# A change to a kernel

A Trainium2 kernel in Tile. Each change is traced through the code before it is run; then its result is given, and at the end why.

## The inputs

From the reference program:

~~~python
D_MODEL = 2048
BATCH = 1
SEQ = 256
DEPTH = 1
CHUNK = 64
NORM_EPS = 1e-6
RW_HEAD_DIM = 64
RW_WIDTH = D_MODEL // 2
RW_HEADS = RW_WIDTH // RW_HEAD_DIM
RW_DECAY_LORA = 96
RW_A_LORA = 96
RW_GATE_LORA = 256
RW_LN_EPS = 64e-5
RW_COLS = 3 * RW_WIDTH + RW_DECAY_LORA + RW_A_LORA + RW_GATE_LORA
RET_HEADS = 8
RET_QK_DIM = 128
RET_V_DIM = 256
RET_QK_WIDTH = RET_HEADS * RET_QK_DIM
RET_V_WIDTH = RET_HEADS * RET_V_DIM
RET_COLS = 2 * RET_QK_WIDTH + 2 * RET_V_WIDTH
ROPE_BASE = 10000.0
GATE_COLS = 2 * D_MODEL
IN_COLS = RW_COLS + RET_COLS + GATE_COLS
N_GROUPS = 4
EXPERTS_PER_GROUP = 8
N_EXPERTS = N_GROUPS * EXPERTS_PER_GROUP
TOP_K = 2
EXPERT_FF = 512
MOE_BLOCK = 128
kernel_name = 'hybrid_rwkv7_retention_hmoe_block'
~~~

## The kernel

This version passes the check below. Parts that the changes do not touch are left out, as marked.

~~~python
import math
import numpy as np
import concourse.bass as bass
import concourse.tile as tile
from concourse import mybir
F32 = mybir.dt.float32
F32R = mybir.dt.float32r
BF16 = mybir.dt.bfloat16
I32 = mybir.dt.int32
AF = mybir.ActivationFunctionType
ALU = mybir.AluOpType
AX = mybir.AxisListType
P = 128
D = 2048
T = 256
KT = D // P
# ... lines 17 to 21 left out
GATE0 = 3520 + 6144
LG = [math.log1p(-(2.0 ** (-5.0 - h))) for h in range(8)]
KSCALE = 128.0 ** -0.5
RING = 3
W2 = 13
W3 = 2
PIECES = ((0, 512), (512, 512), (1024, 512), (1536, 256), (1792, 256))
V_MU, V_W0, V_A0, V_KK, V_KA, V_RK, V_LG, V_LB, V_RN, V_G1, V_G2, V_G2K, V_EPS = (
    0, 28, 36, 44, 52, 60, 68, 76, 84, 100, 116, 132, 148)
NV = 152
class Pool:
    def __init__(self, tc, **kw):
        self.cm = tc.tile_pool(**kw)
        self.pool = self.cm.__enter__()
    def tile(self, *a, **k):
        return self.pool.tile(*a, **k)
    def close(self):
# ... lines 39 to 45 stand in the diff
    def mx(name):
        return ps.tile([P, 512], F32, tag="mx", name=name, bufs=2)
    def rx(name):
# ... lines 49 to 65 stand in the diff
    hl = [hp.tile([P, 4, T], F32R, name=f"hl{i}") for i in range(4)]
# ... lines 67 to 77 stand in the diff
                nc.scalar.activation(hh[i][:, k, :], xts[i][:, k, :], AF.Copy, scale=g1)
                nc.vector.scalar_tensor_tensor(hl[i][:, k, :], xts[i][:, k, :], g1, hh[i][:, k, :].bitcast(F32),
                                               op0=ALU.mult, op1=ALU.subtract)
        for k in range(4 * i, 4 * i + 4):
            sq = rw.tile([P, T], F32, tag="S", name=f"sq{k}", bufs=2) if k else acc
            nc.scalar.activation(sq, xts[i][:, k % 4, :], AF.Square)
            if k:
# ... lines 85 to 90 stand in the diff
        for tb in range(2):
            nc.tensor.matmul(ssp[:, T + 2 * tb:T + 2 * tb + 2], acc[:, tb * P:tb * P + P], ones[:, 0:2], start=True,
                             stop=True)
        nc.scalar.activation(rs, ssp[:, :T + 4], AF.Sqrt, scale=1.0 / D, bias=col(V_EPS))
# ... lines 95 to 100 stand in the diff
            wh = whl.tile([P, 1024], F32R, tag="wh", name=f"wh{cnt[0]}")
            wl = whl.tile([P, 1024], F32R, tag="wl", name=f"wl{cnt[0]}")
            cnt[0] += 1
            wh, wl = (t[:, :w.shape[1] * n].rearrange("p (k c) -> p k c", c=n) for t in (wh, wl))
            nc.scalar.activation(wh, w, AF.Copy)
            nc.vector.tensor_sub(wl, w, wh.bitcast(F32))
# ... lines 107 to 164 stand in the diff
        if min(rows) == P:
            nc.vector.tensor_mul(raw[:, :, 1:], pt, rsb)
            nc.vector.tensor_sub(out, raw[:, :, :T], raw[:, :, 1:])
        else:
            r = min(rows)
            nc.vector.tensor_mul(raw[:r, :, 1:], pt[:r], rsb[:r])
            nc.vector.tensor_sub(out[:r], raw[:r, :, :T], raw[:r, :, 1:])
        for c in range(2):
# ... lines 173 to 197 stand in the diff
    def v2(t):
        return t.rearrange("p (c t) -> p c t", t=T)
    def c4(t):
        return t.rearrange("p q (c t) -> p q c t", t=64)
    def rwkv_pre(z, r, k, v, H):
# ... lines 203 to 209 stand in the diff
        def vc(base, q):
            return col(base + 2 * z + q)
        pw, pa = v2(mx(f"pw{z}")), v2(mx(f"pa{z}"))
        for q in range(2):
# ... lines 214 to 221 stand in the diff
        for q in range(2):
# ... lines 223 to 229 stand in the diff
        for e in range(2):
            nc.vector.tensor_mul(H["pcm"][:, :, js, e], tP[:, :, :, 64].rearrange("p q c -> p c q"),
                                 bones[:, 64 * e:64 * e + 1].unsqueeze(1).to_broadcast([P, 4, 2]))
        kk, s2, nrm = tA, tB, tB
# ... lines 234 to 243 stand in the diff
                                       op1=ALU.mult)
        nc.vector.tensor_mul(ar[:, :, :, 64:], c4(r), tP[:, :, :, 1:])
        nc.vector.tensor_mul(kk, kk, tD)
        nc.vector.tensor_mul(bk[:, :, :, 0:64], c4(kk), c4(tC))
        kp = tD
        for q in range(2):
            nc.vector.tensor_scalar(kp[:, q, :], tD[:, q, :], -1.0, vc(V_KA, q), op0=ALU.add, op1=ALU.mult)
        nc.vector.scalar_tensor_tensor(kp, kp, 1.0, k, op0=ALU.add, op1=ALU.mult)
        nc.vector.tensor_mul(bk[:, :, :, 64:], c4(kp), c4(tC))
        rk = tB
# ... lines 254 to 260 stand in the diff
                for c in range(2):
                    for q in range(2):
                        nc.tensor.matmul(pg[:, c, q, :], bk[s, q, 2 * cc + c, :], ar[s, q, 2 * cc + c, :],
                                         start=True, stop=True)
# ... lines 265 to 284 stand in the diff
                 UV=rw.tile([P, 4, 8, 64], F32, tag="UV", name=f"UV{hf}"),
                 M=rw.tile([P, 4, 8, P], F32, tag="M", name=f"M{hf}"),
# ... lines 287 to 297 stand in the diff
                              M[o, :, :, o].rearrange("s c h t -> s (c h) t"))
        nc.sync.dma_start(At, scr[0])
        nc.gpsimd.memset(Tn, 0.0)
        nc.gpsimd.memset(Tn.rearrange("p a b -> p (a b)")[:, ::33], 1.0)
        for s in range(31):
            n, m = 31 - s, s + 1
            tmp = rw.tile([64, 272], F32, tag="tt", name=f"tt{hf}_{s}", bufs=1)
            tv = tmp[:, :n * m].rearrange("p (a b) -> p a b", b=m)
# ... lines 306 to 320 stand in the diff
            for u in range(16):
# ... lines 322 to 335 stand in the diff
            pz = mx(f"pz{hf}{c}")[:64].rearrange("p (h x) -> p h x", x=64)
            for j in range(4):
                if c:
                    nc.tensor.matmul(pz[:, 2 * j:2 * j + 2, :], ar[:, j, c, 0:64], S[:, j], start=True, stop=False,
                                     skip_group_check=True)
                for e in range(2):
                    h = 2 * j + e
# ... lines 343 to 352 stand in the diff
                    nc.tensor.matmul(pS[:, j], BK[:, j, c, :], UV[:, c, 2 * j:2 * j + 2, :], start=True, stop=True)
                Sn = rw.tile([P, 4, 2, 64], F32, tag="S", name=f"S{hf}{c}", bufs=2)
                pcb = pcm[:, c].unsqueeze(3).to_broadcast([P, 4, 2, 64])
                if c:
                    nc.vector.tensor_add(Sn, pS, S)
                    nc.vector.tensor_mul(Sn, Sn, pcb)
                else:
                    nc.vector.tensor_mul(Sn, pS, pcb)
            py = mx(f"pY{hf}{c}")[:, :T].rearrange("p (j t) -> p j t", t=64)
            for j in range(4):
                if c:
                    nc.tensor.matmul(py[:, j, :], S[:, j], ar[:, j, c, 64:], start=True, stop=False,
                                     skip_group_check=True)
                for e in range(2):
                    h, s = 2 * j + e, slice(64 * e, 64 * e + 64)
# ... lines 368 to 392 stand in the diff
                    nc.tensor.matmul(pgt[:, q, :], lg[:, kq, q * P:q * P + P], lo[:, 2 + kq, :], start=kq == 0,
                                     stop=kq == 1)
            nc.vector.tensor_mul(oa[z], ym, pgt)
    def rotate(pt, name):
        t = rt.tile([P, 2, T], F32, tag=name[0], name=f"r{name}", bufs=2)
        nc.vector.tensor_mul(t, pt, rsb)
        sw = rt.tile([P, 2, T], F32, tag="sw", name=f"sw{name}", bufs=1)
        nc.sync.dma_start(sw[0:64], t[64:])
        nc.sync.dma_start(sw[64:], t[0:64])
        nc.vector.tensor_mul(t, t, cossin[:, 0:1, :].to_broadcast([P, 2, T]))
        nc.vector.tensor_mul(sw, sw, cossin[:, 1:2, :].to_broadcast([P, 2, T]))
# ... lines 404 to 409 stand in the diff
            c0 = RET0 + 2048 + 1024 * hf + 512 * j
            pv = proj_tm(w_in[:, c0:c0 + 512], KT, hsrc, f"v{hf}{j}")
# ... lines 412 to 446 stand in the diff
                nc.vector.tensor_mul(g, pts[e], rsb)
                s = rt.tile([P, 2, T], F32, tag="s2", name=f"sg{h}", bufs=1)
                nc.scalar.activation(s, g, AF.Sigmoid)
                nc.vector.tensor_mul(s, g, s)
# ... lines 451 to 495 stand in the diff
            return th[:, kt % 2, :], tl[:, kt % 2, :]
        return f
    mh = {}
    for b in range(4):
        pa = proj_cm(I["w_up_a"][:, 512 * b:512 * b + 512], 8, pair_src(oah), CT4, f"ua{b}")
        for j in range(2):
            nc.vector.tensor_mul(gates["a", b, j], pa[j], gates["a", b, j])
        pb = proj_cm(I["w_up_b"][:, 512 * b:512 * b + 512], 16, pair_src(obh), CT4, f"ub{b}")
        for j in range(2):
            ga, gb = gates["a", b, j], gates["b", b, j]
            nc.vector.tensor_mul(gb, pb[j], gb)
            nc.vector.tensor_add(ga, ga, gb)
            th, tl = gtile(f"mh{b}{j}", F32R), gtile(f"ml{b}{j}", F32R)
            nc.scalar.activation(th, ga, AF.Copy)
# ... lines 510 to 515 stand in the diff
    logits = logits_of(tc, env, wr, gtile)
    nc.sync.dma_start(x1, I["x"].rearrange("(b p) c -> p b c", p=P))
    for i, (c0, n) in enumerate(PIECES):
        cs = slice(c0, c0 + n)
        pts = proj_tm(I["w_out"][:, cs], KT, pair_src(mh), f"wo{i}", n)
        for tb in range(2):
            nc.vector.tensor_add(x1[:, tb, cs], x1[:, tb, cs], pts[tb])
            nc.scalar.activation(pts[tb], x1[:, tb, cs], AF.Square, accum_out=sq[:, tb, i:i + 1])
        if not i:
            nc.scalar.activation(env["junk"], sq[:, 0, 0:1], AF.Sqrt)
        for kt in range(c0 // P, (c0 + n) // P, 2):
# ... lines 527 to 532 stand in the diff
def logits_of(tc, env, wr, gtile):
    nc = tc.nc
    ps, x1, vec, ident = env["ps"], env["x1"], env["vec"], env["ident"]
    pl = env["pl"] = [ps.tile([P, 512], F32, tag="mx", name=f"pl{tb}", bufs=2) for tb in range(2)]
    def block(kt):
        pts = [ps.tile([P, T], F32, tag="rx", name=f"pt{kt + k}", bufs=2) for k in range(2)]
        ht = gtile(f"ht{kt}")
        for k in range(2):
            for tb in range(2):
                nc.tensor.transpose(pts[k][:, tb * P:tb * P + P], x1[:, tb, (kt + k) * P:(kt + k + 1) * P], ident)
        for k in range(2):
            g = vec[:, V_G2K + kt + k:V_G2K + kt + k + 1]
            if k:
                nc.vector.tensor_scalar(ht[:, k, :], pts[k], g, None, op0=ALU.mult)
# ... lines 547 to 553 left out
def route(tc, env):
    nc = tc.nc
    mo, ps, x1, xh = env["mo"], env["ps"], env["x1"], env["h2n"]
    vec, iota, pl = env["vec"], env["iota"], env["pl"]
    def mx(name):
        return ps.tile([P, 512], F32, tag="mx", name=name, bufs=2)
    def sm(name, *shape):
        return mo.tile([P, *shape], F32, name=name)
    r2 = sm("r2", 2)
    nc.vector.tensor_reduce(r2, env["ss"], axis=AX.X, op=ALU.add)
    nc.scalar.activation(r2, r2, AF.Sqrt, scale=1.0 / D, bias=vec[:, V_EPS:V_EPS + 1])
    nc.vector.reciprocal(r2, r2)
    lg = sm("lg", 2, 36)
    for tb in range(2):
# ... lines 568 to 576 left out
        nc.vector.tensor_tensor(e, v, bc(m.unsqueeze(2), 2, n), op=ALU.is_equal)
# ... lines 578 to 580 left out
        nc.vector.tensor_tensor(e, e, bc(mn.unsqueeze(2), 2, n), op=ALU.is_equal)
# ... lines 582 to 589 left out
    before, same = (mo.tile([P, 2, 8, 8], F32, tag="hh", name=n, bufs=2) for n in ("before", "same"))
    ea, eb = bc(ei.unsqueeze(3), 2, 8, 8), bc(ei.unsqueeze(2), 2, 8, 8)
    nc.vector.tensor_tensor(before, eb, ea, op=ALU.is_gt)
    nc.vector.tensor_tensor(same, eb, ea, op=ALU.is_equal)
# ... lines 594 to 596 left out
    nc.vector.tensor_reduce(pos, before, axis=AX.X, op=ALU.add)
# ... lines 598 to 601 left out
    pr = mx("pr")[:, :2 * NE].rearrange("p (b e) -> p b e", e=NE)
# ... lines 603 to 605 left out
    rk = sm("rk", 2, NE)
    nc.vector.tensor_scalar(rk, mf, -1e4, 1e4, op0=ALU.mult, op1=ALU.add)
    nc.vector.tensor_add(rk, rk, pr)
    for i in range(4):
        ks = slice(4 * i, 4 * i + 4)
        for tb in range(2):
            nc.scalar.activation(xh[:, tb, ks, :], x1[:, tb].rearrange("p (c k) -> p k c", k=KT)[:, ks, :], AF.Copy,
                                 scale=r2[:, tb:tb + 1])
    def weights():
        gx, gw, w1, w2 = sm("gx", 2, 4), sm("gw", 2), sm("w1", 2), sm("w2", 2)
# ... lines 616 to 627 left out
        nc.vector.tensor_scalar(w1, w2, 1.0, None, op0=ALU.add)
# ... lines 629 to 637 left out
        for tb in range(2):
# ... lines 639 to 647 left out
def experts(tc, I, env, out, rk, wt, tagp, weights=None):
    nc = tc.nc
    mo, ps, x1, xh = env["mo"], env["ps"], env["x1"], env["h2n"]
    vec, ident, iota = env["vec"], env["ident"], env["iota"]
    res = None
# ... lines 653 to 658 left out
    def mx(name):
        return ps.tile([P, 512], F32, tag="mx", name=tagp + name, bufs=2)
    def rx(name):
        return ps.tile([P, 512], F32, tag="rx", name=tagp + name, bufs=2)
    def pj(name):
        return ps.tile([P, 512], F32, tag="pj", name=tagp + name, bufs=4)
# ... lines 665 to 669 left out
        pt = mx(f"ht{e}")[:, :P].rearrange("p (k s) -> p k s", s=SL)
# ... lines 671 to 679 left out
        pt = mx(f"dt{name}")[:, :T].rearrange("p (b t) -> p b t", t=P)
        for tb in range(2):
# ... lines 682 to 686 left out
    for g in range(NG):
        es = slice(4 * g, 4 * g + 4)
        last = g == NG - 1
        Dg = mo.tile([P, 2, 4, SL], F32, tag="Dg", name=f"{tagp}Dg{g}", bufs=2)
        for tb in range(2):
# ... lines 692 to 708 left out
        for e4 in range(4):
# ... lines 710 to 727 left out
            if not e4:
                if weights and not g:
                    res = weights()
# ... lines 731 to 746 left out
            for k in range(4):
                t = chunk(f"{tagp}d{e}_{k}")
                nc.sync.dma_start(t, wd[:, k, :].rearrange("p (a b) -> p a b", a=4))
                for j in range(4):
                    nc.tensor.matmul(pd[32 * j:32 * j + 32, :], hT[:, k, :], t[:, j, :], start=k == 0, stop=k == 3,
                                     skip_group_check=True)
            for j in range(4):
                dst, src = Y4[sl, 512 * j:512 * j + 512], pd[32 * j:32 * j + 32, :]
# ... lines 755 to 758 left out
            if e4 == 3 or (last and e4 == 1):
                n = SL * e4 + SL
                for tb in range(2):
                    for j in range(4):
                        cs = slice(512 * j, 512 * j + 512)
# ... lines 764 to 770 left out
    def down(i):
        c0, n = PIECES[i]
        pd = pj(f"pdL{i}")
        for q, (wd, hT) in enumerate(hL):
            t = chunk(f"{tagp}dL{i}{q}")
            nc.sync.dma_start(t[:, :, :n], wd[:, :, c0:c0 + n])
            for k in range(4):
                o = 64 * q + 32 * (k % 2)
                nc.tensor.matmul(pd[o:o + 32, :n], hT[:, k, :], t[:, k, :n], start=k < 2, stop=k > 1,
                                 skip_group_check=True)
        YL = mo.tile([P, 512], F32, tag="XE", name=f"{tagp}YL{i}", bufs=4)
# ... lines 782 to 784 left out
    for i, (c0, n) in enumerate(PIECES):
        YL, cs = nxt, slice(c0, c0 + n)
        if i + 1 < len(PIECES):
            nxt = down(i + 1)
        for tb in range(2):
# ... lines 790 to 793 left out
        for tb in range(2):
            nc.vector.tensor_mul(env["oo"][tb][:, cs], x1[:, tb, cs], env["fg"][:, cs])
    sf = mo.tile([P, 2], F32, name=f"{tagp}sf")
    nc.vector.tensor_reduce(sf, env["ss"], axis=AX.X, op=ALU.add)
    nc.scalar.activation(sf, sf, AF.Sqrt, scale=1.0 / D, bias=vec[:, V_EPS:V_EPS + 1])
    nc.vector.reciprocal(sf, sf)
    for tb in range(2):
        for h in range(2):
            cs = slice(1024 * h, 1024 * h + 1024)
            for i in range(2):
                oc = env["oo"][tb][:, 1024 * h + 512 * i:1024 * h + 512 * i + 512]
                if i:
                    nc.scalar.activation(oc, oc, AF.Copy, scale=sf[:, tb:tb + 1])
                else:
                    nc.vector.tensor_scalar(oc, oc, sf[:, tb:tb + 1], None, op0=ALU.mult)
            nc.sync.dma_start(out[tb * P:tb * P + P, cs], env["oo"][tb][:, cs])
    return res
# ... lines 811 to 825 stand in the diff
        env["x1"] = env["x1p"].tile([P, 2, D], F32, name="x1")
        env["w2"] = Pool(tc, name="w2", bufs=W2, side="left", reuse_waits="tile")
        for nm, shape in (("iota", [P, 40]), ("tri", [P, 8, 8]), ("b36", [P, 36])):
            env[nm] = env["x1p"].tile(shape, F32, name=nm)
            nc.sync.dma_start(env[nm], C[nm].to_broadcast(shape) if nm == "b36" else C[nm])
        env["lt"] = env["x1p"].tile([P, P], BF16, name="lt")
        nc.sync.dma_start(env["lt"], C["lt"])
        env["ones16"] = env["x1p"].tile([P, P], BF16, name="ones16")
        nc.vector.memset(env["ones16"], 1.0)
    env["open_moe"] = open_moe
    phase1(tc, I, C, env, dbg)
# ... lines 837 to 844 stand in the diff
    rounds = nc.values_load(nr[0:1, 0:1], min_val=0, max_val=7)
# ... lines 846 to 852 stand in the diff
    i = np.arange(P)
    c["ident"] = np.eye(P, dtype=np.float32)
    c["bones"] = np.kron(np.eye(2), np.ones((64, 64))).astype(np.float32)
    s = i[:, None] % 64
    t = i[None, :] % 64
    c["mask"] = np.where(i[None, :] < 64, s < t, s <= t).astype(np.float32)
    d0 = np.ones((P, T), np.float32)
    d0[:, ::64] = 0
    c["d0"] = d0
    half = np.float32(64)
    inv = np.float32(10000.0) ** (-np.arange(64, dtype=np.float32) / half)
    ang = (np.arange(T, dtype=np.float32)[None, :] * inv[:, None]).astype(np.float32)
# ... lines 865 to 871 stand in the diff
    return c
def pack(inputs):
    g = {k: np.asarray(v) for k, v in inputs.items()}
    def cols(a):
        return np.ascontiguousarray(a.reshape(-1, P).T)
    vec = np.zeros((P, NV), np.float32)
    mu = g["mu_shift"][0]
    vec[:, V_MU:V_MU + 24] = cols(mu[:3072])
# ... lines 880 to 882 left out
    for base, nm in ((V_W0, "rw_w0"), (V_A0, "rw_a0"), (V_KK, "rw_k_k"), (V_KA, "rw_k_a"), (V_RK, "rw_r_k"),
                     (V_LG, "rw_lnx_g"), (V_LB, "rw_lnx_b"), (V_RN, "ret_norm_g"), (V_G1, "norm1_g")):
        a = cols(g[nm][0])
        vec[:, base:base + a.shape[1]] = a
# ... lines 887 to 892 left out
    for nm in ("w_in", "rw_w2", "rw_a2", "rw_g2", "w_up_a", "w_up_b", "w_out"):
        A[nm] = np.ascontiguousarray(g[nm][0])
    for nm in ("e_gate", "e_up", "e_down"):
# ... lines 896 to 903 left out
def kernel(**inputs):
# ... lines 905 to 908 left out
    arrays, I, C = {}, {}, {}
    for src, dst, pre in ((A, I, "in_"), (Cc, C, "cst_")):
        for name, a in src.items():
            arrays[f"{pre}{name}_dram"] = a
            dst[name] = nc.dram_tensor(f"{pre}{name}_dram", a.shape, mybir.dt.from_np(a.dtype),
# ... lines 914 to 919 left out
~~~

## The check

Each version is built for the chip and then run in the instruction-level simulator with its race detector on. The run must end, and the outputs must be finite and agree with the reference within bounds. A version can fail by a data race, a semaphore race, a deadlock, NaN or inf, wrong values, a read of memory that it has not written, or a refusal by the build. The simulator fills memory that was never written with NaN and refuses most reads of bytes that still belong to an earlier tile. Tile gives a tile its slot at its first write; tiles of one tag take their slots in the order in which the code first writes them, while other ready work may be reordered; a deadlock over slots is found when the kernel is built.

## Change 1, to the kernel above

~~~diff
--- before.py
+++ after.py
@@ -39,7 +39,7 @@
         self.cm.__exit__(None, None, None)
 def phase1(tc, I, C, env, dbg):
     nc = tc.nc
-    cst, ring, ps = env["cst"], env["ring"], env["ps"]
+    cst, ps = env["cst"], env["ps"]
     vec, ident = env["vec"], env["ident"]
     def pj(name):
         return ps.tile([P, 512], F32, tag="pj", name=name, bufs=4)
@@ -49,17 +49,26 @@
         return ps.tile([P, 512], F32, tag="rx", name=name, bufs=2)
     def col(i):
         return vec[:, i:i + 1]
-    whl = Pool(tc, name="whl", bufs=2, side="right")
+    ring = Pool(tc, name="ring", bufs=5, side="right")
+    whl = Pool(tc, name="whl", bufs=3, side="right")
     op = Pool(tc, name="o", bufs=1, side="left")
     hp = Pool(tc, name="h", bufs=1, side="left")
     rt = Pool(tc, name="ret", bufs=1, side="left")
+    rl = Pool(tc, name="rl", bufs=1, side="left")
     rw = Pool(tc, name="rw", bufs=1, side="right")
-    bones, ones = rt.tile([P, P], F32, name="bones"), rt.tile([P, P], F32, name="ones")
-    nc.vector.memset(ones, 1.0)
+    bonr, oner = rt.tile([P, P], F32R, name="bonr"), rt.tile([P, P], F32R, name="oner")
+    bones, ones = bonr.bitcast(F32), oner.bitcast(F32)
+    def parts(src, pool, tag, name):
+        s = pool.tile([P, 2, src.shape[1]], F32R, tag=tag, name=f"{name}s")
+        nc.scalar.activation(s[:, 0], src, AF.Copy)
+        nc.vector.tensor_sub(s[:, 1], src, s[:, 0].bitcast(F32))
+        return s
+    def colsum(dst, w, s):
+        for i in range(2):
+            nc.tensor.matmul(dst, w, s[:, i], start=not i, stop=i == 1)
     mask = rw.tile([P, P], F32, name="mask")
     d0 = rw.tile([P, T], F32, name="d0")
     cossin = rt.tile([P, 2, 256], F32, name="cossin")
-    dist = rt.tile([P, 256], F32, name="dist")
     xt = rw.tile([P, KT, T], F32, tag="M", name="xt")
     xts = [xt[:, 4 * i:4 * i + 4, :] for i in range(4)]
     hh = [hp.tile([P, 4, T], F32R, name=f"hh{i}") for i in range(4)]
@@ -67,11 +76,11 @@
     acc = rw.tile([P, T], F32, tag="tt", name="acc")
     xq = [0]
     def load_x():
-        i = xq[0]
-        if i == 4:
+        i, odd = divmod(xq[0], 2)
+        xq[0] += 1
+        if odd or i > 3:
             return
-        xq[0] += 1
-        with tc.high_priority(6000):
+        with tc.high_priority(3000):
             nc.sync.dma_start(xts[i], I["xT"][:, 4 * i:4 * i + 4, :])
             for k in range(4):
                 g1 = col(V_G1 + 4 * i + k)
@@ -85,6 +94,9 @@
                 nc.vector.tensor_add(acc, acc, sq)
     rs = hp.tile([P, T + 4], F32, name="rs")
     rsb = rs[:, :T].unsqueeze(1).to_broadcast([P, 2, T])
+    one = rw.tile([P, P], F32, tag="raw", name="one")
+    nc.vector.memset(one, 1.0)
+    nc.vector.tensor_copy(oner, one)
     def x_stats():
         ssp = mx("ssp")
         nc.tensor.matmul(ssp[:, :T], ones, acc, start=True, stop=True)
@@ -95,6 +107,23 @@
         nc.vector.reciprocal(rs, rs)
     def hsrc(k):
         return hh[k // 4][:, k % 4, :], hl[k // 4][:, k % 4, :]
+    clock, chains = [0.0], []
+    def start(gen):
+        chains.append([gen, clock[0]])
+        return chains[-1]
+    def step(c):
+        try:
+            c[1] = max(c[1], clock[0]) + next(c[0])
+        except StopIteration:
+            chains.remove(c)
+    def tick(us):
+        clock[0] += us
+        for c in list(chains):
+            while c in chains and c[1] <= clock[0]:
+                step(c)
+    def finish(c):
+        while c in chains:
+            step(c)
     cnt = [0]
     def split(w, n):
         with tc.high_priority(3000):
@@ -107,58 +136,55 @@
         return wh, wl
     def load(src, k0, n, name, nmax=512):
         load_x()
-        w = ring.tile([P, 4, 512], F32, tag="w", name=name)
+        w = ring.tile([P, 1024], F32, tag="w", name=name)
+        w = w.rearrange("p (k c) -> p k c", c=nmax)[:, :, :n]
         with tc.high_priority(3000):
-            w = w.rearrange("p a b -> p (a b)").rearrange("p (k c) -> p k c", c=nmax)[:, :, :n]
-            ks = 2048 // nmax
-            step = ks // 2 if xq[0] == 1 else ks
-            for k in range(0, ks, step):
-                nc.sync.dma_start(w[:, k:k + step, :],
-                                  src.rearrange("(k p) c -> p k c", p=P)[:, k0 + k:k0 + k + step, :])
-        return w
+            nc.sync.dma_start(w, src.rearrange("(k p) c -> p k c", p=P)[:, k0:k0 + 1024 // nmax, :])
+        return split(w, n)
     def proj_cm(src, nkt, rhs, cts, name):
         n = max(o + w for o, w in cts)
         pts = [pj(f"{name}p{i}") for i in range((len(cts) + 1) // 2)]
-        for q in range(nkt // 4):
-            w = load(src, 4 * q, n, f"{name}w{q}")
-            for u in range(2):
-                wh, wl = split(w[:, 2 * u:2 * u + 2, :n], n)
-                for pi, pt in enumerate(pts):
-                    for k in range(2):
-                        kt = 4 * q + 2 * u + k
-                        xh, xl = rhs(kt)
-                        for c in range(2):
-                            o, cw = cts[2 * pi + c]
-                            dst = pt[:cw, c * T:(c + 1) * T]
-                            last = kt == nkt - 1
-                            nc.tensor.matmul(dst, wh[:, k, o:o + cw], xh, start=kt == 0 and c == 0, stop=False,
-                                             skip_group_check=True)
-                            nc.tensor.matmul(dst, wh[:, k, o:o + cw], xl, start=False, stop=False,
-                                             skip_group_check=True)
-                            nc.tensor.matmul(dst, wl[:, k, o:o + cw], xh, start=False, stop=last,
-                                             skip_group_check=True)
+        for q in range(nkt // 2):
+            wh, wl = load(src, 2 * q, n, f"{name}w{q}")
+            for pi, pt in enumerate(pts):
+                for k in range(2):
+                    kt = 2 * q + k
+                    xh, xl = rhs(kt)
+                    for c in range(2):
+                        o, cw = cts[2 * pi + c]
+                        dst = pt[:cw, c * T:(c + 1) * T]
+                        last = kt == nkt - 1
+                        nc.tensor.matmul(dst, wh[:, k, o:o + cw], xh, start=kt == 0 and c == 0, stop=False,
+                                         skip_group_check=True)
+                        nc.tensor.matmul(dst, wh[:, k, o:o + cw], xl, start=False, stop=False,
+                                         skip_group_check=True)
+                        nc.tensor.matmul(dst, wl[:, k, o:o + cw], xh, start=False, stop=last,
+                                         skip_group_check=True)
+                tick(0.95)
         return [p.rearrange("p (c t) -> p c t", t=T) for p in pts]
     def proj_tm(src, nkt, lhs, name, n=512):
         pts = [pj(f"{name}t{i}")[:, :n] for i in range(2)]
-        per = 2048 // n
+        per = 1024 // n
         for q in range(nkt // per):
-            w = load(src, per * q, n, f"{name}w{q}", n)
-            for u in range(2):
-                h = per // 2
-                wh, wl = split(w[:, h * u:h * u + h, :], n)
-                for tb in range(2):
-                    for k in range(h):
-                        kt = per * q + h * u + k
-                        xh, xl = lhs(kt)
-                        ts = slice(tb * P, tb * P + P)
-                        nc.tensor.matmul(pts[tb], xh[:, ts], wh[:, k, :], start=kt == 0, stop=False)
-                        nc.tensor.matmul(pts[tb], xl[:, ts], wh[:, k, :], start=False, stop=False)
-                        nc.tensor.matmul(pts[tb], xh[:, ts], wl[:, k, :], start=False, stop=kt == nkt - 1)
+            wh, wl = load(src, per * q, n, f"{name}w{q}", n)
+            for tb in range(2):
+                for k in range(per):
+                    kt = per * q + k
+                    xh, xl = lhs(kt)
+                    ts = slice(tb * P, tb * P + P)
+                    nc.tensor.matmul(pts[tb], xh[:, ts], wh[:, k, :], start=kt == 0, stop=False)
+                    nc.tensor.matmul(pts[tb], xl[:, ts], wh[:, k, :], start=False, stop=False)
+                    nc.tensor.matmul(pts[tb], xh[:, ts], wl[:, k, :], start=False, stop=kt == nkt - 1)
+                tick(0.95)
         return pts
     CT4 = [(0, 128), (128, 128), (256, 128), (384, 128)]
     w_in = I["w_in"]
     def pblock(c0, name):
         return proj_cm(w_in[:, c0:c0 + 512], KT, hsrc, CT4, name)
+    def recip(t):
+        for q in range(t.shape[1]):
+            for c in range(0, t.shape[2], P):
+                nc.vector.reciprocal(t[:, q, c:c + P], t[:, q, c:c + P])
     def shifted(pt, out, mu, rows, name):
         raw = rw.tile([P, 2, T + 1], F32, tag="raw", name=f"raw{name}", bufs=1)
         nc.gpsimd.memset(raw[:, :, 0:1], 0.0)
@@ -173,25 +199,30 @@
             r = rows[c]
             nc.vector.scalar_tensor_tensor(out[:r, c, :], out[:r, c, :], vec[:r, mu + c:mu + c + 1],
                                            raw[:r, c, 1:], op0=ALU.mult, op1=ALU.add)
-    lo = rw.tile([P, 4, T], F32, name="lo")
+    lo = rl.tile([P, 4, T], F32, name="lo")
     pts = proj_cm(w_in[:, 3072:3520], KT, hsrc, [(0, 96), (96, 96), (192, 128), (320, 128)], "lora")
     x_stats()
-    for t, src in ((mask, "mask"), (d0, "d0"), (cossin, "cossin"), (dist, "dist"), (ident, "ident"),
-                   (bones, "bones")):
+    bon = rw.tile([P, P], F32, tag="S", name="bon", bufs=2)
+    for t, src in ((mask, "mask"), (d0, "d0"), (cossin, "cossin"), (ident, "ident"),
+                   (bon, "bones")):
         nc.sync.dma_start(t, C[src])
+    nc.vector.tensor_copy(bonr, bon)
     shifted(pts[0], lo[:, 0:2, :], V_MU + 24, (96, 96), "la")
     shifted(pts[1], lo[:, 2:4, :], V_MU + 26, (P, P), "lb")
     nc.scalar.activation(lo[:96, 0, :], lo[:96, 0, :], AF.Tanh)
     nc.scalar.activation(lo[:, 2:4, :], lo[:, 2:4, :], AF.Sigmoid)
-    oa = [op.tile([P, 2, T], F32, name=f"oa{z}") for z in range(4)]
-    ob = [op.tile([P, 2, T], F32, name=f"ob{z}") for z in range(8)]
-    def rkv(hf):
+    oar = [op.tile([P, 2, T], F32R, name=f"oa{z}") for z in range(4)]
+    obr = [op.tile([P, 2, T], F32R, name=f"ob{z}") for z in range(8)]
+    oa, ob = [t.bitcast(F32) for t in oar], [t.bitcast(F32) for t in obr]
+    def rkv(hf, before=None):
         res = {}
         for i, nm in enumerate("rkv"):
             pts = pblock(i * 1024 + hf * 512, f"{nm}{hf}")
+            if nm == "v" and before:
+                finish(before)
             for j in range(2):
                 z = 2 * hf + j
-                t = rw.tile([P, 2, T], F32, tag=nm, name=f"{nm}s{z}", bufs=2)
+                t = (rl if nm == "v" else rw).tile([P, 2, T], F32, tag=nm, name=f"{nm}s{z}", bufs=2)
                 shifted(pts[j], t, V_MU + 8 * i + 2 * z, (P, P), f"{nm}{z}")
                 res[nm, z] = t
         return res
@@ -203,7 +234,7 @@
         js = slice(2 * (z % 2), 2 * (z % 2) + 2)
         hs = slice(4 * (z % 2), 4 * (z % 2) + 4)
         bk, ar, UV, M = H["bk"][:, js], H["ar"][:, js], H["UV"][:, :, hs], H["M"][:, :, hs]
-        lw = rw.tile([96, 2, 256], F32, tag="lw", name=f"lw{z}")
+        lw = rw.tile([P, 2, 256], F32, tag="lw", name=f"lw{z}")[:96]
         cs = slice(256 * z, 256 * z + 256)
         nc.sync.dma_start(lw[:, 0, :], I["rw_w2"][:, cs])
         nc.sync.dma_start(lw[:, 1, :], I["rw_a2"][:, cs])
@@ -214,8 +245,14 @@
             nc.tensor.matmul(pw[:, q, :], lw[:, 0, q * P:q * P + P], lo[:96, 0, :], start=True, stop=True)
         for q in range(2):
             nc.tensor.matmul(pa[:, q, :], lw[:, 1, q * P:q * P + P], lo[:96, 1, :], start=True, stop=True)
-        AB = rw.tile([P, 2, 2, T], F32, tag="AB", name=f"AB{z}")
-        CD = rw.tile([P, 2, 2, T], F32, tag="CD", name=f"CD{z}")
+        for q in range(2):
+            pv = mx(f"pv{z}{q}").rearrange("p (c x) -> p c x", x=P)
+            for c in range(4):
+                nc.tensor.matmul(pv[64:, c, :], v[:, q, 64 * c:64 * c + 64], ident, start=True, stop=True)
+            nc.scalar.activation(UV[64:, :, 2 * q:2 * q + 2, :],
+                                 pv[64:].rearrange("p c (e x) -> p c e x", e=2), AF.Copy)
+        AB = rl.tile([P, 2, 2, T], F32, tag="AB", name=f"AB{z}")
+        CD = rl.tile([P, 2, 2, T], F32, tag="CD", name=f"CD{z}")
         tA, tB, tC, tD = AB[:, 0], AB[:, 1], CD[:, 0], CD[:, 1]
         for q in range(2):
             nc.scalar.activation(tA[:, q, :], pw[:, q, :], AF.Sigmoid, bias=vc(V_W0, q))
@@ -223,7 +260,7 @@
             nc.scalar.activation(tD[:, q, :], pa[:, q, :], AF.Sigmoid, bias=vc(V_A0, q))
         for q in range(2):
             nc.vector.tensor_tensor_scan(tB[:, q, :], d0, tA[:, q, :], 0.0, op0=ALU.mult, op1=ALU.add)
-        tP = rw.tile([P, 2, 4, 65], F32, tag="tP", name=f"P_{z}")
+        tP = rw.tile([P, 2, 4, 65], F32, tag="raw", name=f"P_{z}")
         nc.gpsimd.memset(tP[:, :, :, 0:1], 1.0)
         nc.scalar.activation(tP[:, :, :, 1:], c4(tB), AF.Exp, scale=-EM05)
         nc.scalar.activation(tC, tB, AF.Exp, scale=EM05)
@@ -234,10 +271,12 @@
         for q in range(2):
             nc.vector.tensor_scalar(kk[:, q, :], k[:, q, :], vc(V_KK, q), None, op0=ALU.mult)
         nc.scalar.activation(s2, kk, AF.Square)
+        st = parts(s2.rearrange("p q t -> p (q t)"), rl, "TN", f"pn{z}")
+        yield 9
         pn = mx(f"pn{z}")
-        nc.tensor.matmul(pn, bones, s2.rearrange("p q t -> p (q t)"), start=True, stop=True)
+        colsum(pn, bonr, st)
         nc.vector.tensor_scalar(nrm, v2(pn), 1e-24, None, op0=ALU.max)
-        nc.vector.reciprocal(nrm, nrm)
+        recip(nrm)
         nc.scalar.activation(nrm, nrm, AF.Sqrt)
         nc.vector.tensor_mul(kk, kk, nrm)
         nc.vector.scalar_tensor_tensor(ar[:, :, :, 0:64], c4(kk), -1.0, tP[:, :, :, 0:64], op0=ALU.mult,
@@ -254,7 +293,11 @@
         for q in range(2):
             nc.vector.scalar_tensor_tensor(rk[:, q, :], r[:, q, :], vc(V_RK, q), kp[:, q, :], op0=ALU.mult,
                                            op1=ALU.mult)
+        st = parts(rk.rearrange("p q t -> p (q t)"), rl, "TN", f"pb{z}")
+        yield 17
         for cc in range(2):
+            if cc:
+                yield 2
             for e in range(2):
                 pg = mx(f"pg{z}{cc}{e}").rearrange("p (c q x) -> p c q x", c=2, q=2)
                 s = slice(64 * e, 64 * e + 64)
@@ -265,20 +308,16 @@
                 for c in range(2):
                     nc.vector.tensor_mul(M[:, 2 * cc + c, e::2, :], pg[:, c],
                                          mask.unsqueeze(1).to_broadcast([P, 2, P]))
-        for q in range(2):
-            pv = mx(f"pv{z}{q}").rearrange("p (c x) -> p c x", x=P)
-            for c in range(4):
-                nc.tensor.matmul(pv[64:, c, :], v[:, q, 64 * c:64 * c + 64], ident, start=True, stop=True)
-            nc.scalar.activation(UV[64:, :, 2 * q:2 * q + 2, :],
-                                 pv[64:].rearrange("p c (e x) -> p c e x", e=2), AF.Copy)
+        yield 1
         pb = mx(f"pb{z}")
-        nc.tensor.matmul(pb, bones, rk.rearrange("p q t -> p (q t)"), start=True, stop=True)
+        colsum(pb, bonr, st)
         nc.vector.tensor_mul(v, v2(pb), v)
         for q in range(2):
             pk = mx(f"pk{z}{q}").rearrange("p (c x) -> p c x", c=4)
             for c in range(4):
                 nc.tensor.transpose(pk[:, c, :], bk[:, q, c, :], ident)
             nc.scalar.activation(bk[:, q], pk, AF.Copy)
+        yield 1
     def rwkv_half(hf, a):
         H = dict(bk=rw.tile([P, 4, 4, P], F32, tag="bk", name=f"bk{hf}"),
                  ar=rw.tile([P, 4, 4, P], F32, tag="ar", name=f"ar{hf}"),
@@ -287,11 +326,11 @@
                  pcm=rw.tile([P, 4, 4, 2], F32, tag="pcm", name=f"pcm{hf}"))
         nc.gpsimd.memset(H["UV"][0:64], 0.0)
         for z in (2 * hf, 2 * hf + 1):
-            rwkv_pre(z, a["r", z], a["k", z], a["v", z], H)
+            yield from rwkv_pre(z, a["r", z], a["k", z], a["v", z], H)
         BK, ar, UV, M, pcm = H["bk"], H["ar"], H["UV"], H["M"], H["pcm"]
         scr = env["dram"].tile([3, 64, 32, 32], F32, tag="scr", name=f"scr{hf}")
-        At = rw.tile([64, 32, 32], F32, tag="AB", name=f"At{hf}")
-        Tn = rw.tile([64, 32, 32], F32, tag="CD", name=f"Tn{hf}")
+        At = rl.tile([64, 32, 32], F32, tag="AB", name=f"At{hf}")
+        Tn = rl.tile([64, 32, 32], F32, tag="CD", name=f"Tn{hf}")
         for sb in range(2):
             o = slice(32 * sb, 32 * sb + 32)
             nc.sync.dma_start(scr[0, 32 * sb:32 * sb + 32].rearrange("u s t -> s u t"),
@@ -306,15 +345,17 @@
             nc.vector.tensor_mul(tv, At[:, s, s + 1:].unsqueeze(2).to_broadcast([64, n, m]),
                                  Tn[:, s, :m].unsqueeze(1).to_broadcast([64, n, m]))
             nc.vector.tensor_add(Tn[:, s + 1:, :m], Tn[:, s + 1:, :m], tv)
+            yield 1.3
         nc.sync.dma_start(scr[2], Tn)
         nc.vector.tensor_copy(At, Tn.rearrange("u t s -> u s t"))
         nc.sync.dma_start(scr[1], At)
-        TN = rw.tile([P, 32, 32], F32, tag="TN", name=f"TN{hf}")
+        TN = rl.tile([P, 32, 32], F32, tag="TN", name=f"TN{hf}")
         nc.sync.dma_start(TN[0:32], scr[2, 0:32].rearrange("u t s -> t u s"))
         for sb in range(2):
             o = slice(32 * sb, 32 * sb + 32)
             nc.sync.dma_start(M[o, :, :, o].rearrange("s c h t -> s (c h) t"),
                               scr[1, 32 * sb:32 * sb + 32].rearrange("u s t -> s u t"))
+        yield 11
         for cc in range(2):
             us = slice(16 * cc, 16 * cc + 16)
             px = mx(f"px{hf}{cc}").rearrange("p (u s) -> p u s", s=32)
@@ -322,14 +363,16 @@
                 nc.tensor.matmul(px[32:64, u, :], M[0:32, 2 * cc + u // 8, u % 8, 32:64], TN[0:32, 16 * cc + u, :],
                                  start=True, stop=True)
             nc.vector.tensor_copy(TN[32:64, us], px[32:64])
+            yield 1.2
             px2 = mx(f"py{hf}{cc}").rearrange("p (u s) -> p u s", s=32)
             for u in range(16):
                 nc.tensor.matmul(px2[0:32, u, :], TN[32:64, 16 * cc + u, :],
                                  M[32:64, 2 * cc + u // 8, u % 8, 32:64], start=True, stop=True)
             nc.vector.tensor_copy(M[0:32, 2 * cc:2 * cc + 2, :, 32:64],
                                   px2[0:32].rearrange("p (c h) s -> p c h s", c=2))
-        yT = rw.tile([P, 4, T], F32, tag="AB", name=f"yT{hf}")
-        ZN = rw.tile([P, 2, 512], F32, tag="CD", name=f"ZN{hf}")
+            yield 1.2
+        yT = rl.tile([P, 4, T], F32, tag="AB", name=f"yT{hf}")
+        ZN = rl.tile([P, 2, 512], F32, tag="CD", name=f"ZN{hf}")
         Z = ZN[0:64, 0].rearrange("p (h x) -> p h x", x=64)
         S = None
         for c in range(4):
@@ -343,10 +386,12 @@
                     nc.tensor.matmul(pz[:, h, :], M[:, c, h, 0:64], UV[:, c, h, :], start=not c, stop=True,
                                      skip_group_check=True)
             nc.vector.tensor_copy(Z, pz)
+            yield 1.2
             pu = mx(f"pu{hf}{c}")[:64].rearrange("p (h x) -> p h x", x=64)
             for h in range(8):
                 nc.tensor.matmul(pu[:, h, :], M[0:64, c, h, 0:64], Z[:, h, :], start=True, stop=True)
             nc.vector.tensor_copy(UV[0:64, c], pu)
+            yield 1.2
             if c < 3:
                 pS = mx(f"pS{hf}{c}").rearrange("p (j e x) -> p j e x", j=4, x=64)
                 for j in range(4):
@@ -368,25 +413,31 @@
                     nc.tensor.matmul(py[s, j, :], UV[:, c, h, :], M[:, c, h, 64:], start=not c, stop=True,
                                      skip_group_check=True)
             nc.scalar.activation(yT[:, :, 64 * c:64 * c + 64], py, AF.Copy)
+            yield 1.2
             if c < 3:
                 S = Sn
         for z in (2 * hf, 2 * hf + 1):
-            lg = rw.tile([P, 2, 256], F32, tag="lg", name=f"lg{z}")
+            lg = rw.tile([P, 2, 256], F32, tag="lw", name=f"lg{z}")
             nc.sync.dma_start(lg, I["rw_g2"][:, 256 * z:256 * z + 256].rearrange("(k p) c -> p k c", p=P))
             ym, sd = yT[:, 2 * (z % 2):2 * (z % 2) + 2, :], v2(ZN[:, 1])
+            st = parts(ym.rearrange("p q t -> p (q t)"), rl, "TN", f"pm{z}")
+            yield 2.5
             pm = mx(f"pm{z}")
-            nc.tensor.matmul(pm, bones, ym.rearrange("p q t -> p (q t)"), start=True, stop=True)
+            colsum(pm, bonr, st)
             nc.vector.scalar_tensor_tensor(ym, v2(pm), -1.0 / 64, ym, op0=ALU.mult, op1=ALU.add)
             nc.scalar.activation(sd, ym, AF.Square)
+            st = parts(sd.rearrange("p q t -> p (q t)"), rl, "TN", f"pq{z}")
+            yield 4
             pq = mx(f"pq{z}")
-            nc.tensor.matmul(pq, bones, sd.rearrange("p q t -> p (q t)"), start=True, stop=True)
+            colsum(pq, bonr, st)
             nc.scalar.activation(sd, v2(pq), AF.Sqrt, scale=1.0 / 64, bias=col(V_EPS + 1))
-            nc.vector.reciprocal(sd, sd)
+            recip(sd)
             nc.vector.tensor_mul(ym, ym, sd)
             for q in range(2):
                 nc.vector.tensor_scalar(ym[:, q, :], ym[:, q, :], col(V_LG + 2 * z + q), col(V_LB + 2 * z + q),
                                         op0=ALU.mult, op1=ALU.add)
             nc.vector.tensor_add(ym, ym, a["v", z])
+            yield 9
             pgt = v2(mx(f"pgt{z}"))
             for q in range(2):
                 for kq in range(2):
@@ -404,6 +455,7 @@
         nc.vector.tensor_add(t, t, sw)
         return t
     def ret_qkv(hf):
+        heads = []
         qs = [rotate(p, f"q{hf}{j}") for j, p in enumerate(pblock(RET0 + 512 * hf, f"q{hf}"))]
         ks = [rotate(p, f"k{hf}{j}") for j, p in enumerate(pblock(RET0 + 1024 + 512 * hf, f"k{hf}"))]
         for j in range(2):
@@ -412,35 +464,43 @@
             vt = rt.tile([P, 2, 512], F32, tag="v", name=f"vt{hf}{j}", bufs=2)
             for tb in range(2):
                 nc.scalar.activation(vt[:, tb, :], pv[tb], AF.Copy, scale=rs[:, T + 2 * tb:T + 2 * tb + 1])
-            for e in range(2):
-                h = 4 * hf + 2 * j + e
-                Dm = rt.tile([P, T], F32, tag="sd", name=f"Dm{h}", bufs=1)
-                nc.scalar.activation(Dm, dist, AF.Exp, scale=LG[h])
-                q, k = qs[j][:, e, :], ks[j][:, e, :]
-                pS = rx(f"ps{h}")
-                nc.tensor.matmul(pS[:, 0:256], k[:, 0:P], q, start=True, stop=True)
-                nc.tensor.matmul(pS[:, 256:384], k[:, P:], q[:, P:], start=True, stop=True)
-                sc = rt.tile([P, 384], F32, tag="sc", name=f"sc{h}", bufs=1)
-                nc.vector.scalar_tensor_tensor(sc[:, 0:256], pS[:, 0:256], KSCALE, Dm, op0=ALU.mult, op1=ALU.mult)
-                nc.vector.scalar_tensor_tensor(sc[:, 256:], pS[:, 256:384], KSCALE, Dm[:, 0:P], op0=ALU.mult,
-                                               op1=ALU.mult)
-                po = rx(f"po{h}").rearrange("p (e t) -> p e t", t=T)
-                for et in range(2):
-                    cs = slice(e * 256 + et * P, e * 256 + et * P + P)
-                    nc.tensor.matmul(po[:, et, :], vt[:, 0, cs], sc[:, 0:256], start=True, stop=False)
-                    nc.tensor.matmul(po[:, et, P:], vt[:, 1, cs], sc[:, 256:], start=False, stop=True)
-                s2 = rt.tile([P, 2, T], F32, tag="s2", name=f"s2{h}", bufs=1)
-                nc.scalar.activation(s2, po, AF.Square)
-                pm = rx(f"pm{h}")
-                for et in range(2):
-                    nc.tensor.matmul(pm[:, :T], ones, s2[:, et, :], start=et == 0, stop=et == 1)
-                sd = rt.tile([P, T], F32, tag="sd", name=f"sd{h}", bufs=1)
-                nc.scalar.activation(sd, pm[:, :T], AF.Sqrt, scale=1.0 / 256, bias=col(V_EPS))
-                nc.vector.reciprocal(sd, sd)
-                nc.vector.tensor_mul(ob[h], po, sd.unsqueeze(1).to_broadcast([P, 2, T]))
-    def ret_g(hf):
+            heads.append(start(ret_heads(hf, j, qs[j], ks[j], vt)))
+        return heads
+    def ret_heads(hf, j, qt, kt, vt):
+        for e in range(2):
+            h = 4 * hf + 2 * j + e
+            Dm = rt.tile([P, T], F32, tag="Dm", name=f"Dm{h}")
+            nc.sync.dma_start(Dm, C["decay"][h])
+            yield 1.3
+            q, k = qt[:, e, :], kt[:, e, :]
+            pS = rx(f"ps{h}")
+            nc.tensor.matmul(pS[:, 0:256], k[:, 0:P], q, start=True, stop=True)
+            nc.tensor.matmul(pS[:, 256:384], k[:, P:], q[:, P:], start=True, stop=True)
+            sc = rt.tile([P, 384], F32, tag="sc", name=f"sc{h}", bufs=1)
+            nc.vector.tensor_mul(sc[:, 0:256], pS[:, 0:256], Dm)
+            nc.vector.tensor_mul(sc[:, 256:], pS[:, 256:384], Dm[:, 0:P])
+            yield 2
+            po = rx(f"po{h}").rearrange("p (e t) -> p e t", t=T)
+            for et in range(2):
+                cs = slice(e * 256 + et * P, e * 256 + et * P + P)
+                nc.tensor.matmul(po[:, et, :], vt[:, 0, cs], sc[:, 0:256], start=True, stop=False)
+                nc.tensor.matmul(po[:, et, P:], vt[:, 1, cs], sc[:, 256:], start=False, stop=True)
+            s2 = rt.tile([P, 2, T], F32, tag="s2", name=f"s2{h}", bufs=1)
+            nc.scalar.activation(s2, po, AF.Square)
+            nc.vector.tensor_add(s2[:, 0, :], s2[:, 0, :], s2[:, 1, :])
+            st = parts(s2[:, 0, :], rt, "sw", f"pr{h}")
+            yield 4
+            pm = rx(f"pm{h}")
+            colsum(pm[:, :T], oner, st)
+            sd = rt.tile([P, T], F32, tag="sd", name=f"sd{h}", bufs=1)
+            nc.scalar.activation(sd, pm[:, :T], AF.Sqrt, scale=1.0 / 256, bias=col(V_EPS))
+            recip(sd.unsqueeze(1))
+            nc.vector.tensor_mul(ob[h], po, sd.unsqueeze(1).to_broadcast([P, 2, T]))
+            yield 2
+    def ret_g(hf, heads):
         for j in range(2):
             pts = pblock(RET0 + 4096 + 1024 * hf + 512 * j, f"g{hf}{j}")
+            finish(heads[j])
             for e in range(2):
                 h = 4 * hf + 2 * j + e
                 g = rt.tile([P, 2, T], F32, tag="sw", name=f"gg{h}", bufs=1)
@@ -451,45 +511,45 @@
                 for et in range(2):
                     nc.vector.scalar_tensor_tensor(ob[h][:, et, :], ob[h][:, et, :], col(V_RN + 2 * h + et),
                                                    s[:, et, :], op0=ALU.mult, op1=ALU.mult)
-    rwkv_half(0, rkv(0))
-    ret_qkv(0)
-    ret_g(0)
-    rwkv_half(1, rkv(1))
-    ret_qkv(1)
-    ret_g(1)
+    chain = None
+    for hf in range(2):
+        chain = start(rwkv_half(hf, rkv(hf, chain)))
+        ret_g(hf, ret_qkv(hf))
+    gates = {}
+    def gate(b, mk):
+        for i, nm in enumerate("ab"):
+            pts = pblock(GATE0 + 2048 * i + 512 * b, f"gate{nm}{b}")
+            for j in range(2):
+                g = mk(f"g{nm}{b}{j}", nm)
+                nc.vector.tensor_mul(g, pts[j], rsb)
+                nc.scalar.activation(g, g, AF.Sigmoid)
+                gates[nm, b, j] = g
+    gate(0, lambda name, nm: rt.tile([P, 2, T], F32, tag="qk"["ab".index(nm)], name=name, bufs=2))
+    finish(chain)
     rw.close()
+    rl.close()
+    if dbg:
+        for z in range(4):
+            nc.sync.dma_start(dbg["oa"][:, 2 * z:2 * z + 2, :], oa[z])
+        for z in range(8):
+            nc.sync.dma_start(dbg["ob"][:, 2 * z:2 * z + 2, :], ob[z])
     gt = Pool(tc, name="gt", bufs=1, side="right", reuse_waits="tile")
     wr = gt.tile([P, KT, 36], F32, name="wr")
     nc.sync.dma_start(wr, C["wr"])
     def gtile(name, dt=F32):
         return gt.tile([P, 2, T], dt, tag="g", name=name, bufs=18)
-    gates = {}
-    for b in range(4):
-        for i, nm in enumerate("ab"):
-            pts = pblock(GATE0 + 2048 * i + 512 * b, f"gate{nm}{b}")
-            for j in range(2):
-                g = gtile(f"g{nm}{b}{j}")
-                nc.vector.tensor_mul(g, pts[j], rsb)
-                nc.scalar.activation(g, g, AF.Sigmoid)
-                gates[nm, b, j] = g
-    rt.close()
-    hp.close()
-    osp = Pool(tc, name="os", bufs=1, side="left", reuse_waits="tile")
-    def split_act(src, name, pool, mk):
+    osp = Pool(tc, name="os", bufs=1, side="right", reuse_waits="tile")
+    def split_o(src, name):
         res = []
-        for i, s in enumerate(src):
-            th, tl = mk(f"{name}h{i}"), mk(f"{name}l{i}")
-            nc.scalar.activation(th, s, AF.Copy)
-            nc.vector.tensor_sub(tl, s, th.bitcast(F32))
-            res.append((th, tl))
+        for i, t in enumerate(src):
+            th, f = osp.tile([P, 2, T], F32R, name=f"{name}{i}"), t.bitcast(F32)
+            nc.scalar.activation(th, f, AF.Copy)
+            nc.vector.tensor_sub(t, f, th.bitcast(F32))
+            res.append((th, t))
         return res
-    oah = split_act(oa, "oas", osp, lambda n: osp.tile([P, 2, T], F32R, name=n))
-    obh = split_act(ob, "obs", osp, lambda n: osp.tile([P, 2, T], F32R, name=n))
-    if dbg:
-        for z in range(4):
-            nc.sync.dma_start(dbg["oa"][:, 2 * z:2 * z + 2, :], oa[z])
-        for z in range(8):
-            nc.sync.dma_start(dbg["ob"][:, 2 * z:2 * z + 2, :], ob[z])
+    oah, obh = split_o(oar, "oas"), split_o(obr, "obs")
+    for b in range(1, 4):
+        gate(b, lambda name, nm: gtile(name))
     def pair_src(lst):
         def f(kt):
             th, tl = lst[kt // 2]
@@ -510,6 +570,8 @@
             nc.vector.tensor_sub(tl, ga, th.bitcast(F32))
             mh[2 * b + j] = (th, tl)
     osp.close()
+    rt.close()
+    hp.close()
     op.close()
     env["open_moe"]()
     x1, sq = env["x1"], env["ss"]
@@ -527,6 +589,7 @@
             logits(kt)
     gt.close()
     whl.close()
+    ring.close()
 NE = 32
 SL = 32
 NG = 8
@@ -811,15 +874,16 @@
 def body(tc, I, C, out, dbg=None):
     nc = tc.nc
     cst = Pool(tc, name="cst", bufs=1, side="left")
-    ring = Pool(tc, name="ring", bufs=RING, side="left")
     ps = Pool(tc, name="ps", bufs=1, space=bass.MemoryType.PSUM)
     dram = Pool(tc, name="dram", bufs=2, space=bass.MemoryType.DRAM)
-    env = dict(cst=cst, ring=ring, ps=ps, dram=dram)
+    env = dict(cst=cst, ps=ps, dram=dram)
     for nm, shape in (("vec", [P, NV]), ("ident", [P, P])):
         env[nm] = cst.tile(shape, F32, name=nm)
     with tc.high_priority(7000):
         nc.sync.dma_start(env["vec"], C["vec"])
     env["ss"] = cst.tile([P, 2, 5], F32, name="ss")
+    nc.vector.memset(env["ss"], 0.0)
+    nc.scalar.activation(env["ss"], env["ss"], AF.Copy)
     env["junk"] = cst.tile([P, 1], F32, name="junk")
     def open_moe():
         env["x1p"] = Pool(tc, name="x1p", bufs=1, side="left", reuse_waits="tile")
@@ -837,8 +901,9 @@
     x1 = env["x1"]
     if dbg and "x1" in dbg:
         nc.sync.dma_start(dbg["x1"].rearrange("(b p) c -> p b c", p=P), x1)
+    env["ring"] = Pool(tc, name="fin", bufs=RING, side="right", reuse_waits="tile")
+    env["w3"] = Pool(tc, name="w3", bufs=W3, side="right", reuse_waits="tile")
     mo = env["mo"] = Pool(tc, name="mo", bufs=1, side="right", reuse_waits="tile")
-    env["w3"] = Pool(tc, name="w3", bufs=W3, side="right", reuse_waits="tile")
     env["h2n"] = mo.tile([P, 2, KT, P], F32, name="h2n")
     rk, wt, weights = route(tc, env)
     nr = experts(tc, I, env, out, rk, wt, "", weights)
@@ -846,7 +911,7 @@
     with tc.For_i(0, rounds):
         nc.vector.tensor_scalar(rk, rk, -float(SL), None, op0=ALU.add)
         experts(tc, I, env, out, rk, wt, "m")
-    for p in (env["w3"], mo, env["w2"], env["x1p"], dram, ps, ring, cst):
+    for p in (mo, env["w3"], env["ring"], env["w2"], env["x1p"], dram, ps, cst):
         p.close()
 def consts():
     c = {}
@@ -865,7 +930,8 @@
     cs, sn = np.cos(ang), np.sin(ang)
     c["cossin"] = np.stack([np.concatenate([cs, cs]), np.concatenate([-sn, sn])], axis=1).astype(np.float32)
     j, ii = np.arange(P)[:, None], np.arange(T)[None, :]
-    c["dist"] = np.where(j // 64 <= ii // 64, np.abs(ii - j), 1e6).astype(np.float32)
+    dist = np.where(j // 64 <= ii // 64, np.abs(ii - j), np.inf)
+    c["decay"] = np.stack([KSCALE * np.exp(dist * lg) for lg in LG]).astype(np.float32)
     c["iota"] = np.tile(np.concatenate([np.arange(32), 32 * np.arange(1, 8), [0]]), (P, 1)).astype(np.float32)
     c["lt"] = (i[:, None] < i[None, :]).astype(mybir.dt.np(BF16))
     c["tri"] = np.tile((i[None, :8] < i[:8, None]).astype(np.float32), (P, 1, 1))
~~~

### Trace

1. Hunks in order.
- Pools: `ring` becomes five 4 KiB slots on the right, `whl` gets three buffers per tag, `rl` is new on the left. `parts` splits fp32 data into two F32R halves, and `colsum` issues two matmuls over them. `dist` goes.
- `load_x`: every second call, priority 3000. `one` takes tag `raw`; `oner` is copied from it.
- A generator scheduler: `start`, `step`, `tick`, `finish`.
- `load`, `proj_cm`, `proj_tm`: 1024-column pieces, one `tick(0.95)` per inner group.
- `recip`; `bon` in tag `S`; `oar`/`obr` as F32R with fp32 views; `v` moves to `rl`.
- `rwkv_pre` and `rwkv_half` become generators; `pv` moves up; `lw`, `lg`, `tP` change tags.
- `ret_qkv` starts one `ret_heads` chain per `j`; these use PSUM tag `rx` and SBUF tags `Dm`, `sc`, `s2`, `sw`, `sd`. `ret_g` finishes them.
- `gates`, `split_o`, pool closes, `ss` initialisation, late `fin` ring, and `C["decay"]` follow.

2. Space, in bytes per partition during the RWKV part. Left: cst about 1216, op 24576, hp 33824, rt 27136 (bonr and oner 1024, cossin 2048, q and k 8192, v 8192, sw 2048, s2 2048, Dm 1024, sc 1536, sd 1024), rl 20480. Right: ring 20480, whl 24576, rw 60128 (mask and d0 1536, M 16384, tt 1088, S 4096, raw 2080, r and k 8192, lw 2048, bk, ar and UV 24576, pcm 128). The total is 212416. The Trainium skill's SBUF page leaves about 208 KiB usable. It fits by about 400 bytes.

3. Does `x_stats` read everything loaded? `lora` calls `load` eight times; `divmod(xq, 2)` gives even calls at 0, 2, 4, 6, so `i` is 0 to 3, with each block issued before its `hsrc` use (`load` number 2i covers kt 4i and 4i+1). All four blocks are present before `x_stats`. `oner` is written from `one` before `ones` is used. Closed.

4. New constants and operands. `decay` at infinite `dist` is `exp(-inf)` = 0, since every LG is negative, and it carries KSCALE; head `h` is indexed by `C["decay"][h]`. The simple `tensor_mul` replaces both factors. `colsum` issues two matmuls, `start=not i`, `stop=i == 1`, into one region. `recip` on `sd.unsqueeze(1)` covers columns 0 to 127 and 128 to 255. `pv` moved above the scaling `tensor_mul(v, v2(pb), v)`, so it still takes the unscaled `v`; UV[0:64] was cleared beforehand and UV[64:] is written there.

5. Tag `TN` in `rl` has one slot. In one chain the order is pn halves, read by `colsum(pn, ...)`, then pb halves, read before `yield 1`, then the TN matrix, last read in the px2 matmuls, then pm and pq halves. Each is read before the next write in the same generator. `finish(before)` ends half 0 before half 1 writes `v`. Closed.

6. The retention chains. How many live `rx` tiles are there at once? `rx` has `bufs=2`. One head does: `pS` written, `yield 2` after `sc` is made; `po` written, s2 and halves made, `yield 4`; then `pm = rx(...)`, and only after it `nc.vector.tensor_mul(ob[h], po, ...)`. So `po` stays live over the `yield 4` and past the write of `pm`. A single chain needs two slots: pS in one, po in the other, pm where pS was. That is exactly full.

7. Do two chains overlap? `ret_qkv` starts chain 0 after the v projection of j=0, then runs `proj_tm` for j=1. There `per` = 1024 // 512 = 2, `nkt // per` = 8, and `tick` sits inside `for tb`, so 16 ticks of 0.95, 15.2 in all. One head yields 1.3 + 2 + 4 + 2 = 9.3; two need 18.6 before rounding up to ticks. Chain 0 is unfinished when chain 1 starts.

8. By hand, clock zero at chain 0's start; `c[1]` is the larger of its time and the clock, plus the yield.
- tick 1 (0.95): Dm, next 2.25.
- tick 3 (2.85): pS, sc, next 4.85.
- tick 6 (5.70): po, next 9.70.
- tick 11 (10.45): pm, ob, next 12.45.
- tick 14 (13.30): second head, Dm, next 14.60.
- tick 16 (15.20): pS, sc, next 17.20.
Chain 1 then starts at 15.20, and `pblock` for g supplies 8 x 2 ticks more.
- tick 17 (16.15): chain 1 Dm, next 17.45.
- tick 19 (18.05): chain 0 po, s2, halves, next 22.05; then chain 1 pS, sc, next 20.05.
- tick 22 (20.90): chain 1 po, s2, halves, next 24.90.
- tick 24 (22.80): chain 0 pm.
The rwkv chain uses `mx` and never advances the clock, so these offsets hold in either half.

9. Slots of `rx` in that order: po of head 1 (chain 0), pS of head 2, po of head 2, pm of head 1. Head 1's po holds one slot. pS of head 2 takes the other and gives it up to head 2's po once `sc` is read out. Then pm of head 1 needs a slot. Head 1's po is freed only by its `ob` multiply, which needs `sd`, which reads pm of head 1. Head 2's po is freed only after pm of head 2, which is written later in the same tag and lacks a slot too. Can reordering break this? First writes of a tag keep code order, so head 2's po always comes before head 1's pm. The cycle is closed.

10. A second look at `sw`, one slot: head 2's halves at tick 22 queue behind head 1's halves, whose reader is `colsum(pm[:, :T], oner, st)` at tick 24. That reader is the matmul blocked in step 9, so this tag gives no way out. `finish(heads[0])` comes after tick 32, when chain 0 has already ended, and adds no instructions.

11. Later places: pool closes keep stack order on each side (rw; rl; osp; rt, hp, op; then gt, whl, ring). `split_o` writes the low part in place after reading the same tile, on separate tile views tracked as one. Nothing there comes before the slot cycle.

12. Weighing: the `rx` cycle follows from fixed Python times and does not depend on the run. The margins of the deciding ticks (20.05 against 19.95 and 20.90, 22.05 against 20.90) leave head 2's po ahead of head 1's pm. The forecast is a deadlock over slots, found when the kernel is built.

Verdict before the run: it deadlocks (chance of passing: 6 in 100).

### Result

The version deadlocked.

~~~text
DeadlockException: Deadlock detected!
Tile rawr3_3219 (needed by I-3220, InstMemset from kernel.py::190) is waiting for a slot of tag 'raw' of pool 'rw' (bufs=1); all of that tag's slots are held by rawr2_3212.
Tile pr2s_2432 (needed by I-2433, InstActivation from kernel.py::63) is waiting for a slot of tag 'sw' of pool 'ret' (bufs=1); all of that tag's slots are held by pr1s_2357.
Tile pm1_2476 (needed by I-2477, InstMatmult from kernel.py::68) is waiting for a slot of tag 'rx' of pool 'ps' (bufs=2); all of that tag's slots are held by po1_2349, po2_2424.
Tile Dm4_4934 (needed by I-4935, InstDMACopy from kernel.py::473) is waiting for a slot of tag 'Dm' of pool 'ret' (bufs=1); all of that tag's slots are held by Dm3_2591.
Tile r1p0_2945 (needed by I-2953, InstMatmult from kernel.py::157) is waiting for a slot of tag 'pj' of pool 'ps' (bufs=4); all of that tag's slots are held by g00p0_2283, g00p1_2284, g01p0_2646, g01p1_2647.
Tile wh83_3048 (needed by I-3050, InstActivation from kernel.py::134) is waiting for a slot of tag 'wh' of pool 'whl' (bufs=3); all of that tag's slots are held by wh80_2949, wh81_2982, wh82_3015.
Tile k1w0_3227 (needed by I-3228, InstDMACopy from kernel.py::142) is waiting for a slot of tag 'w' of pool 'ring' (bufs=5); all of that tag's slots are held by r1w3_3046, r1w4_3079, r1w5_3112, r1w6_3145, r1w7_3178.
Tile lg2_6578 (needed by I-6579, InstDMACopy from kernel.py::421) is waiting for a slot of tag 'lw' of pool 'rw' (bufs=1); all of that tag's slots are held by lw3_4745.
If the tiles on a line above must be live at the same time, raise bufs= for their tag or give some of them another tag.
  line 982, in kernel: with tile.TileContext(nc) as tc:
~~~

## Why change 1 failed

Another version passed the same check. Against the failing version:

~~~diff
--- before.py
+++ after.py
@@ -160,7 +160,7 @@
                                          skip_group_check=True)
                         nc.tensor.matmul(dst, wl[:, k, o:o + cw], xh, start=False, stop=last,
                                          skip_group_check=True)
-                tick(0.95)
+                tick(1.28)
         return [p.rearrange("p (c t) -> p c t", t=T) for p in pts]
     def proj_tm(src, nkt, lhs, name, n=512):
         pts = [pj(f"{name}t{i}")[:, :n] for i in range(2)]
@@ -175,7 +175,7 @@
                     nc.tensor.matmul(pts[tb], xh[:, ts], wh[:, k, :], start=kt == 0, stop=False)
                     nc.tensor.matmul(pts[tb], xl[:, ts], wh[:, k, :], start=False, stop=False)
                     nc.tensor.matmul(pts[tb], xh[:, ts], wl[:, k, :], start=False, stop=kt == nkt - 1)
-                tick(0.95)
+                tick(1.28)
         return pts
     CT4 = [(0, 128), (128, 128), (256, 128), (384, 128)]
     w_in = I["w_in"]
@@ -211,9 +211,8 @@
     shifted(pts[1], lo[:, 2:4, :], V_MU + 26, (P, P), "lb")
     nc.scalar.activation(lo[:96, 0, :], lo[:96, 0, :], AF.Tanh)
     nc.scalar.activation(lo[:, 2:4, :], lo[:, 2:4, :], AF.Sigmoid)
-    oar = [op.tile([P, 2, T], F32R, name=f"oa{z}") for z in range(4)]
-    obr = [op.tile([P, 2, T], F32R, name=f"ob{z}") for z in range(8)]
-    oa, ob = [t.bitcast(F32) for t in oar], [t.bitcast(F32) for t in obr]
+    oab = [op.tile([P, 2, T], F32, tag="o", name=f"o{z}", bufs=12) for z in range(12)]
+    oa, ob = oab[:4], oab[4:]
     def rkv(hf, before=None):
         res = {}
         for i, nm in enumerate("rkv"):
@@ -539,15 +538,14 @@
     def gtile(name, dt=F32):
         return gt.tile([P, 2, T], dt, tag="g", name=name, bufs=18)
     osp = Pool(tc, name="os", bufs=1, side="right", reuse_waits="tile")
-    def split_o(src, name):
-        res = []
-        for i, t in enumerate(src):
-            th, f = osp.tile([P, 2, T], F32R, name=f"{name}{i}"), t.bitcast(F32)
-            nc.scalar.activation(th, f, AF.Copy)
-            nc.vector.tensor_sub(t, f, th.bitcast(F32))
-            res.append((th, t))
-        return res
-    oah, obh = split_o(oar, "oas"), split_o(obr, "obs")
+    osr = []
+    for i, f in enumerate(oab):
+        th = osp.tile([P, 2, T], F32R, name=f"oh{i}")
+        tl = (op if i else osp).tile([P, 2, T], F32R, tag="o", name=f"ol{i}", bufs=12 if i else 1)
+        nc.scalar.activation(th, f, AF.Copy)
+        nc.vector.tensor_sub(tl, f, th.bitcast(F32))
+        osr.append((th, tl))
+    oah, obh = osr[:4], osr[4:]
     for b in range(1, 4):
         gate(b, lambda name, nm: gtile(name))
     def pair_src(lst):
~~~

The message says `pm1` waits for a slot of tag `rx` (bufs=2), held by `po1` and `po2`. In `ret_heads`, `po` lives across `yield 4` until `nc.vector.tensor_mul(ob[h], po, ...)`, which needs `sd`, which reads `pm`. With `tick(0.95)`, the 16 ticks of the second v projection reach 15.20, while two heads yield 18.6 in all. So chain 1 starts while chain 0 is in its second head (h=1). Counted from chain 0's start, `po1` is written at tick 19 (18.05), `po2` at tick 22 (20.90), `pm1` at tick 24 (22.80). First writes within a tag keep code order, the check's rule, so `pm1` needs one of the two slots. `po1` waits on `pm1`; `po2` waits on `pm2`, which comes later. `pr2s` behind `pr1s` on `sw` and the other lines likely follow from this.

Before the change the same allocations ran one head at a time, with no yields, so each head's `pm` was first written before the next head's `po`.

`tick(1.28)` moves `po1` to tick 15 (19.20), starts chain 1 at 20.48, and puts `pm1` at tick 19 (24.32), before `po2` at tick 21 (26.88). That removes the cycle for this fixed order; safety still hangs on the constants, since bufs stays 2.

On a chip. The build stops while the instructions are being ordered, so no program exists and nothing reaches a chip.

The trace in hindsight. Step 1 is wrong on one point by the diff: `lw` keeps its tag `lw` and only grows from 96 to 128 partitions, while `lg` moves into that tag; nothing later rests on it. Steps 7 to 9 decided it: the tick count of 16 against 18.6, the run of both chains to tick 24, and the slot order that leaves `pm1` with neither slot. The message names exactly the tiles that step 9 predicts, `po1` and `po2`. Step 10's `sw` queue also appears, as `pr2s` held off by `pr1s`. Step 11's words "tracked as one" rest on a guess about how the views are followed; this result does not settle it. The space total of 212416 bytes in step 2 recounts correctly.

To carry over. When a change interleaves generators that share a slot tag whose slots their long-lived tiles can fill (here bufs=2), run its Python clock by hand and check that no second chain's long-lived tile is first written between the first chain's long-lived tile and the tile that releases it.
